# A change to a kernel

A Trainium2 kernel in raw Bass. Each change is traced through the code before it is run; then its result is given, and at the end why.

## The inputs

From the reference program:

~~~python
D_MODEL = 1024
BATCH = 1
SEQ = 256
DEPTH = 1
N_MEM = 256
GRID_W = 64
EPS = 1e-6
ATT_HEADS = 8
ATT_KV_HEADS = 2
ATT_HEAD_DIM = 64
ATT_Q_DIM = ATT_HEADS * ATT_HEAD_DIM
ATT_KV_DIM = ATT_KV_HEADS * ATT_HEAD_DIM
ATT_BLOCK = 128
ROPE_THETA = 10000.0
ROPE_PAIRS_PER_AXIS = ATT_HEAD_DIM // 4
HG_HEADS = 4
HG_HEAD_K = 128
HG_HEAD_V = 128
HG_KEY_DIM = HG_HEADS * HG_HEAD_K
HG_VAL_DIM = HG_HEADS * HG_HEAD_V
HG_CHUNK = 32
MIX_WIDTH = ATT_Q_DIM + HG_VAL_DIM
IN_SPLITS = (ATT_Q_DIM, ATT_KV_DIM, ATT_KV_DIM, HG_KEY_DIM, HG_KEY_DIM, HG_KEY_DIM, HG_VAL_DIM, HG_VAL_DIM)
N_IN = ATT_Q_DIM + 2 * ATT_KV_DIM + 3 * HG_KEY_DIM + 2 * HG_VAL_DIM
X_HEADS = 4
X_HEAD_DIM = D_MODEL // X_HEADS
D_FF = 2816
CONV_W = 3
CHUNK = 64
Q_BLOCK = 128
RMS_EPS = 1e-6
MAX_STREAM_OFFSET_CHUNKS = 512
DA_HEADS = 8
DA_HEAD_DIM = 64
DA_QK_WIDTH = DA_HEADS * 2 * DA_HEAD_DIM
DA_V_DIM = 2 * DA_HEAD_DIM
DA_V_WIDTH = DA_HEADS * DA_V_DIM
MLA_HEADS = 8
MLA_Q_RANK = 384
MLA_KV_RANK = 256
def setup_inputs(seed=0):
    out = dict(first_inputs(seed))
    for name, value in second_inputs(seed + 1).items():
        if name != "x":
            out[name + "_2"] = value
    return out
def setup_inputs(seed=0):
    import zlib
    import numpy as np
    out = dict(_drawn_inputs(seed))
    spreads = {}
    factors = {'q_norm_g': 8.0,
     'k_norm_g': 6.89,
     'conv_b': 3.45,
     'lambda_q1_2': 64.0,
     'lambda_k1_2': 5.265,
     'lambda_q2_2': 36.04,
     'lambda_k2_2': 27.048,
     'da_subln_2': 13.831,
     'q_a_norm_2': 8.0,
     'kv_a_norm_2': 4.694,
     'ln_ffn_post_2': 2.782}
    for name, (base, spread) in spreads.items():
        noise = np.random.default_rng([zlib.crc32(name.encode()), seed]).standard_normal(out[name].shape)
        drawn = base * np.exp(spread * noise) if base else spread * noise
        out[name] = jnp.asarray(drawn.astype(out[name].dtype))
    for name, factor in factors.items():
        out[name] = (out[name] * factor).astype(out[name].dtype)
    return out
~~~

## The kernel

This version passes the check below. Parts that the changes do not touch are left out, as marked.

~~~python
from contextlib import ExitStack
import numpy as np
import concourse.bass as bass
from concourse import mybir
F32 = mybir.dt.float32
F32R = mybir.dt.float32r
I32 = mybir.dt.int32
ALU = mybir.AluOpType
ACT = mybir.ActivationFunctionType
AX = mybir.AxisListType
P = 128
S = 256
# ... lines 13 to 47 left out
GAINS = ["pre_mix_g", "mem_norm_g", "pre_x_g", "pre_ffn_g", "ln_mix_pre_2", "ln_ffn_pre_2"]
# ... lines 49 to 101 left out
def build(nc, a, out):
    ctx = ExitStack()
    with ctx:
# ... lines 105 to 108 left out
        SLOTS, SLOT = 2, KT * 512
# ... lines 110 to 114 left out
        TA, TB = ([sb(n + part, [P, KT * S], F32R) for part in ("hi", "lo")] for n in ("ta", "tb"))
# ... lines 116 to 136 left out
        def pair(T, at=0, k=KT, n=S):
            return tuple(v3(part, at, k, n) for part in T)
        x = v3(XR, 0, R, D)
        rows = v3(B[0], 0, R, D)
        hT1, memT, mixT, hTx, oxT, hTf1 = pair(TA), pair(TB), pair(TA), pair(TB), pair(TA), pair(TB)
# ... lines 142 to 186 left out
        for n in GAINS:
            stats[n] = (stat(R if n in ("pre_mix_g", "mem_norm_g") else 2 * R), stat(R))
# ... lines 189 to 238 left out
        def gain_at(name):
            return COL_GAIN + KT * GAINS.index(name)
        named = {}
        def s(name):
            if name not in named:
                named[name] = sem(name)
            return named[name]
        chunks = []
        def chunk(name, w, k, c0, n):
            chunks.append((name, w[0:k * P, c0:c0 + n], k, n))
        w_in, w_in2 = a["w_in"], a["w_in_2"]
        AQ, AKV, HQ = 0, 512, 768
        chunk("hff", w_in, KT, HQ + 512, 512)
        chunk("hfb", w_in, KT, HQ + 1024, 512)
        chunk("hq", w_in, KT, HQ, 512)
        chunk("hi", w_in, KT, HQ + 1536, 512)
        chunk("aq", w_in, KT, AQ, 512)
        chunk("akv", w_in, KT, AKV, 256)
        chunk("hg", w_in, KT, HQ + 2048, 512)
        for i in range(3):
            chunk(f"xkv{i}", a["w_xkv"], KT, 512 * i, 512)
        for n in ("w_out", "w_xq", "w_xo"):
            for i in range(2):
                chunk(f"{n}{i}", a[n], KT, 512 * i, 512)
            if n == "w_out":
                chunk("xkv3", a["w_xkv"], KT, 512 * 3, 512)
        FFN1_AT = len(chunks)
        chunk("cq", w_in2, KT, 3072, Q_RANK)
        chunk("ckvr", w_in2, KT, 3072 + Q_RANK, KV_RANK + MLA_ROPE)
        for i, n in enumerate(["qa0", "qa1", "ka0", "ka1", "va0", "va1"]):
            chunk(n, w_in2, KT, 512 * i, 512)
        for i, n in enumerate(["ga0", "ga1", "gb0", "gb1"]):
            chunk(n, w_in2, KT, 3776 + 512 * i, 512)
        QCOLS = 4 * MLA_QK
        chunk("uq0", a["w_uq_2"], Q_RANK // P, 0, QCOLS)
        chunk("uq1", a["w_uq_2"], Q_RANK // P, QCOLS, QCOLS)
        chunk("ukv", a["w_ukv_2"], KV_RANK // P, 0, 2048)
        for n in ("w_proj_a_2", "w_proj_b_2", "w_o_2"):
            for i in range(2):
                chunk(f"{n}{i}", a[n], KT, 512 * i, 512)
        index = {c[0]: i for i, c in enumerate(chunks)}
        slot_of = {c[0]: (i + (i >= FFN1_AT)) % SLOTS for i, c in enumerate(chunks)}
        weights_in = [sem(f"weights_in{i}") for i in range(SLOTS)]
        slot_use, slot_before, used = {}, {}, [0] * SLOTS
# ... lines 283 to 289 stand in the diff
        def weights(name):
            _, _, k, n = chunks[index[name]]
            return v3(ring, slot_of[name] * SLOT, k, n)
        pieces, pieces_of = [], {}
        def piece(name, src, k0=0):
            pieces_of.setdefault(name, []).append(len(pieces))
            pieces.append((name, src, k0))
        T_FORM = ("hff", "hfb", "hq", "xkv0", "xkv1", "w_xq0", "w_xq1")
        for name, _, k, n in chunks:
            w = weights(name)
            if name in T_FORM:
                for c in range(0, n, P):
                    piece(name, w[:, :, c:c + P])
            elif name in ("uq0", "uq1"):
                w = w.rearrange("p k (h d) -> p k h d", d=MLA_QK)
                for i in range(2):
                    piece(name, w[:, :, 2 * i:2 * i + 2, 0:MLA_NOPE])
                piece(name, w[:, :, :, MLA_NOPE:MLA_QK])
            elif name == "ukv":
                w = w.rearrange("p k (h d) -> p k h d", d=2 * P)
                for part in (0, P):
                    for i in range(2):
                        piece(name, w[:, :, 4 * i:4 * i + 4, part:part + P])
            else:
                step_k = PIECE // n
                for k0 in range(0, k, step_k):
                    piece(name, w[:, k0:min(k0 + step_k, k), :], k0)
        POOL_LO = ("xkv2", "ga0", "ga1", "gb0", "gb1", "uq0", "uq1", "w_proj_a_20", "w_proj_a_21")
        lo_there, lo_counts = [], {"lo_dve": 0, "lo_pool": 0}
# ... lines 319 to 355 left out
        def _(pe):
# ... lines 357 to 389 left out
            def gemm_rows(name, T, part=None, readers=1):
                _, _, k, n = chunks[index[name]]
                count = len(pieces_of[name])
                lo, end = {None: (0, count), 0: (0, count // 2), 1: (count // 2, count)}[part]
                keys = [f"{name}.{r}" for r in range(R)]
                for q in range(lo, end):
# ... lines 396 to 400 left out
                    for r, key in enumerate(keys):
                        o = bank[banks.at[key][0]][:, 0:n]
                        for i in range(w[0].shape[1]):
                            tile_there(k0 + i)
                            mm = products(o, [t[:, k0 + i, r * P:(r + 1) * P] for t in T],
# ... lines 406 to 409 left out
            def cols_half(name, T, half, readers=1):
                key = f"{name}.{half}"
                for j in range(2):
# ... lines 413 to 416 left out
                    for i in range(KT):
                        tile_there(i)
                        mm = products(o, [t[:, i, :] for t in w], [t[:, i, :] for t in T], i == 0, i == KT - 1)
# ... lines 420 to 422 left out
            def turn(key, src, tiles, b, readers):
                banks.take(pe, key, b, readers)
                for j, k in enumerate(tiles):
                    for r in range(R):
                        mm = pe.transpose(bank[b][:, j * S + r * P:j * S + (r + 1) * P],
                                          src[:, r, k * P:(k + 1) * P], ident)
# ... lines 429 to 439 left out
            turn_norm("pre_mix_g")
            turned_tiles("pre_mix_g")
            for half in range(2):
                cols_half("hff", hT1, half)
            for half in range(2):
                cols_half("hfb", hT1, half)
            for half in range(2):
                cols_half("hq", hT1, half)
            turn_norm("mem_norm_g")
            def halves(T, h, head, r):
                base = T[:, head * S + r * P:head * S + (r + 1) * P]
# ... lines 451 to 485 left out
            after_level(0, (gemm_rows, "hi", hT1, 0))
            after_level(1, (gemm_rows, "hi", hT1, 1))
            after_level(2, (gemm_rows, "aq", hT1, 0))
            after_level(3, (gemm_rows, "aq", hT1, 1))
            after_level(4, (gemm_rows, "akv", hT1))
            after_level(5, (gemm_rows, "hg", hT1, 0))
            after_level(6, (gemm_rows, "hg", hT1, 1))
# ... lines 493 to 604 left out
            def ffn(f, T, norm):
# ... lines 606 to 613 left out
                def up(i, g):
                    for j in range(2):
# ... lines 616 to 621 left out
                        for c in range(2):
# ... lines 623 to 625 left out
                            for k in range(KT):
                                tile_there(k)
                                mm = products(o[:, c * S:(c + 1) * S], [t[:, k, :] for t in w],
                                              [t[:, k, :] for t in T], k == 0, k == KT - 1)
                            mm.then_inc(s(f"ffn{f}_halves"), 1)
                def down(i, g, first=False, end=False):
                    if first:
                        for m in range(4):
                            banks.take(pe, f"ffn{f}.{m}", M[m])
                    for k in range(2):
# ... lines 636 to 639 left out
                        for r in range(R):
                            for c in range(2):
                                mm = products(bank[M[2 * c + r]][:, :],
                                              [t[:, k, r * P:(r + 1) * P] for t in ffTs[f][g]],
                                              [t[:, c] for t in w], first and k == 0, end and k == 1, check=False)
                                if end and k == 1:
                                    mm.then_inc(banks.fill(f"ffn{f}.{2 * c + r}"), 1)
                        if not (end and k == 1):
# ... lines 648 to 650 left out
                down(0, 0, first=True)
# ... lines 652 to 658 left out
                down(FF_ITERS - 1, 0, end=True)
# ... lines 660 to 673 left out
            def turn_rope(name, src, done):
                pe.wait_ge(s("rope2"), done)
                for m in range(4):
                    turn(f"{name}T.{m}", src, [2 * m, 2 * m + 1], M[m], 1)
# ... lines 678 to 792 left out
                for m in range(4):
                    b = next_g()
                    turn(f"oaT.{m}", oa, [2 * m, 2 * m + 1], b, 2)
            def oa_ready():
                for m in range(4):
                    pe.wait_ge(*banks.empty(f"oaT.{m}"))
            attend("mla", MLA_HEADS, ready_mla, scores_mla, values_mla, (P, S),
                   fill=[(turn_oa, ()), (oa_ready, ())] +
                        [(gemm_rows, (f"w_proj_a_2{c}", oaT, r)) for c in range(2) for r in range(R)])
            for h in range(MLA_HEADS):
                operand(h, f"mla.o{h}")
            for c in range(2):
                gemm_rows(f"w_proj_b_2{c}", obT)
            for m in range(4):
                pe.wait_ge(s("merged"), 2 if m < 2 else 3)
                if m >= 2:
                    pe.wait_ge(s("merged_last"), 1)
                turn(f"mergedT.{m}", merged, [2 * m, 2 * m + 1], M[m], 2)
            turned_tiles("mergedT")
            for c in range(2):
                gemm_rows(f"w_o_2{c}", mergedT)
            ffn(2, hTf2, "ln_ffn_pre_2")
        @block.sync
        def _(sp):
            def load(name):
                _, w, k, n = chunks[index[name]]
                before = slot_before[name]
                if index[name] >= FFN1_AT and index[name] - SLOTS < FFN1_AT:
                    sp.wait_ge(s("ffn1_lo"), (down_half if slot_of[name] else up_half)(
# ... lines 822 to 829 stand in the diff
                        if not (isinstance(i, int) and i == 0):
                            sp.wait_ge(s(f"ffn{f}_lo"), up_half(i - 1, 2 * j + 1) + 1)
                        sp.dma_start(FFN_RAW[n], w[:, bass.ds(i * FF_STEP, FF_STEP)].rearrange("(k p) n -> p k n", p=P)
                                     ).then_inc(s(f"ffn{f}_{n}_in"), 16)
                def down_rows(i, what="down"):
                    if what == "down" and not (isinstance(i, int) and i == 0):
                        sp.wait_ge(s(f"ffn{f}_lo"), down_half(i - 1, 1) + 1)
                    sp.dma_start(FFN_RAW[what],
                                 down[bass.ds(i * FF_STEP, FF_STEP), :].rearrange("(k p) n -> p k n", p=P)
                                 ).then_inc(s(f"ffn{f}_{what}_in"), 16)
                before = chunks[:FFN1_AT] if f == 1 else chunks
                for slot in range(SLOTS):
                    name = [c[0] for c in before if slot_of[c[0]] == slot][-1]
                    sp.wait_ge(*lo_done(pieces_of[name][-1]))
                    up(0) if slot == 0 else down_rows(0)
                between()
                up(1)
                down_rows(FF_ITERS - 1, "last_down")
                with sp.Fori(2, FF_ITERS) as i:
                    up(i)
                    down_rows(i - 1)
            def row_gain(name, before=None):
                if before is not None:
                    sp.wait_ge(s(before), 4)
                sp.dma_start(ROWG[:, :], a[name].partition_broadcast(P)).then_inc(s("rowg"), 16)
            names = [c[0] for c in chunks]
            gain_before = {"aq": ("post_mix_g", None), "w_xo0": ("post_x_g", "w_out_added"),
                           "qa1": ("ln_mix_post_2", "ffn1_added")}
# ... lines 858 to 862 left out
            sp.dma_start(x, a["x"].rearrange("(r p) n -> p r n", p=P)).then_inc(s("x_in"), 16)
            for t, lo, src in COL_PARTS[0::2]:
                sp.dma_start(stage_col[t][lo:lo + src.shape[0], :], src).then_inc(s("col_in"), 16)
            load_all(names[:SLOTS])
            sp.dma_start(mem, a["mem"].rearrange("(r p) n -> p r n", p=P)).then_inc(s("mem_in"), 16)
            sp.dma_start(masks[:, :, :], a["masks"].rearrange("p (l n) -> p l n", n=P)).then_inc(s("masks_in"), 16)
# ... lines 869 to 876 left out
            for r in range(R):
                for c in range(2):
                    sp.wait_ge(s("ffn2_added"), 2 * r + c + 1)
                    sp.dma_start(o[:, r, c * 512:(c + 1) * 512], x[:, r, c * 512:(c + 1) * 512]).then_inc(s("stored"), 16)
            sp.wait_ge(s("stored"), 16 * 4)
        @block.gpsimd
        def _(pool):
# ... lines 884 to 900 left out
            def split_lo(name, first=0, end=None):
                for m in pieces_of[name][first:end]:
# ... lines 903 to 913 left out
            rstd_of("pre_mix_g")
# ... lines 915 to 943 left out
            def rstd_oa(part):
                at = part * R * DA_HEADS // 2
                q = slice(at, at + R * DA_HEADS // 2)
# ... lines 947 to 968 left out
                    pool.wait_ge(s("rope2"), 2 * (n + 1))
                    pool.tensor_copy(kr[:, r, 64:128], kr[:, r, 0:64]).then_inc(s("kr_rows"), 1)
            rstd_oa(1)
            for name in ("w_proj_a_20", "w_proj_a_21"):
                split_lo(name)
            for c in range(2):
                for r in range(R):
                    pool.wait_ge(*banks.empty(f"w_proj_a_2{c}.{r}"))
                    pool.wait_ge(s("gates"), r + 1)
                    q = slice(c * 512, (c + 1) * 512)
                    pool.tensor_tensor(merged[:, r, q], y_a[:, r, q], siga[:, r, q], ALU.mult
                                       ).then_inc(s("y_a_gated"), 1)
            for c, r in ((0, 0), (0, 1), (1, 0)):
                pool.wait_ge(s("y_a_gated"), 2 * c + r + 1)
                pool.wait_ge(*banks.empty(f"w_proj_b_2{c}.{r}"))
                m = merged[:, r, c * 512:(c + 1) * 512]
                pool.tensor_tensor(m, m, sigb[:, r, c * 512:(c + 1) * 512], ALU.add).then_inc(s("merged"), 1)
            rstd_post("w_o_2")
            rstd_post("ln_ffn_pre_2")
            rstd_post("ffn2")
        @block.scalar
        def _(act):
            act.dma_start(cst[:, :], a["tables"]).then_inc(s("const_in"), 16)
            for t, lo, src in COL_PARTS[1::2]:
                act.dma_start(stage_col[t][lo:lo + src.shape[0], :], src).then_inc(s("col_in"), 16)
            hi_at = [0]
            def ahead(upto):
                while hi_at[0] < min(upto, len(pieces)):
# ... lines 997 to 1003 stand in the diff
            def ahead_of(name, n):
                ahead(pieces_of[name][0] + n)
            def pre_norm(name, src, waits, T, gain, between, added=None, before=None, after=lambda: None):
                for w in waits:
                    act.wait_ge(*w)
                if added:
                    before()
                for r in range(R):
                    if not added:
                        act.activation(rows[:, r, :], src[:, r, :], ACT.Square,
                                       accum_out=stats[name][0][:, r:r + 1]).then_inc(s(f"{name}_sq"), 1)
                    else:
                        for c in range(2):
                            act.wait_ge(s(added), 2 * r + c + 1)
                            q = slice(c * 512, (c + 1) * 512)
                            act.activation(rows[:, r, q], src[:, r, q], ACT.Square,
                                           accum_out=stats[name][0][:, 2 * c + r:2 * c + r + 1]
                                           ).then_inc(s(f"{name}_sq"), 1)
                if added:
                    between()
                act.wait_ge(s(f"{name}_rstd"), 1)
                act.activation(rows[:, 0, :], src[:, 0, :], ACT.Copy,
                               scale=stats[name][1][:, 0:1]).then_inc(s(f"{name}_rows"), 1)
                after()
                if name == "pre_mix_g":
                    act.wait_ge(*banks.empty("cols"))
                elif not added:
                    between()
                for m in range(4):
                    key = f"{name}.{m}"
                    act.wait_ge(*banks.full(key))
                    for j in range(2):
                        k = 2 * m + j
                        i = act.activation(T[0][:, k, :], bank[M[m]][:, j * S:(j + 1) * S], ACT.Copy,
                                           scale=COL[:, gain + k:gain + k + 1])
                    i.then_inc(banks.release(key), 1)
                if name == "pre_mix_g":
                    between()
            def hi_of(key, T, m, scale=1.0):
                act.wait_ge(*banks.full(key))
# ... lines 1044 to 1050 stand in the diff
            act.activation(ropec[:, :, 0:32], ang[:, 1], ACT.Sin).then_inc(s("sincos"), 1)
            ahead_of("hff", 5)
            act.wait_ge(s("lam_dots"), 1)
            act.activation(lam_e, lam_dot, ACT.Exp).then_inc(s("lam_exp"), 1)
            ahead_of("hff", 7)
            act.wait_ge(s("lb_shift"), 2)
            act.activation(lb_e, lb_e, ACT.Exp).then_inc(s("lb_exp"), 1)
            def apply(key, dst, func):
                act.wait_ge(*banks.full(key))
                act.activation(dst, bank[banks.at[key][0]][:, 0:512], func).then_inc(banks.release(key), 1)
            for half in range(2):
                ahead_of("hff", 5 + 2 * half)
                apply(f"hff.{half}", FD[:, half * 512:(half + 1) * 512], ACT.Sigmoid)
            for half in range(2):
                ahead_of("hfb", 5 + 2 * half)
                apply(f"hfb.{half}", FD[:, NS + half * 512:NS + (half + 1) * 512], ACT.Sigmoid)
            def scan_inputs():
                for d, n in enumerate(("ff", "fb")):
                    act.wait_ge(s(f"{n}_ready"), 2)
                    for half in range(2):
                        lo = d * NS + half * 512
                        act.activation(KD[:, lo:lo + 512], FD[:, lo:lo + 512], ACT.Identity,
                                       bias=1.0, scale=-1.0).then_inc(s("k_ready"), 1)
                ahead_of("hq", 5)
                apply("hq.0", hq[:, 0:512], ACT.Silu)
                ahead_of("hq", 6)
                apply("hq.1", hq[:, 512:1024], ACT.Silu)
            pre_norm("mem_norm_g", mem, [(s("mem_in"), 16)] + [banks.full(f"pre_mix_g.{m}") for m in range(4)],
                     memT, gain_at("mem_norm_g"), scan_inputs)
# ... lines 1080 to 1132 left out
            def attend(name, units, spans, fill=(), v_every=1, limit=len(pieces)):
                turned = [u for u in range(units) if (u + 1) % v_every == 0]
                for step in range(units + 1):
                    if step < units:
                        u = step
                        act.wait_ge(s(f"{name}_max"), (1 if spans[0] == S else R) * (u + 1))
                        if u >= 4:
                            before = u - 4 if u - 4 in turned else u - 3
                            act.wait_ge(*banks.full(f"{name}.t{before}"))
# ... lines 1142 to 1177 left out
            def post(name, keys, first=0):
                for i, key in enumerate(keys, first):
# ... lines 1180 to 1183 left out
            def post_rows(name, between=lambda: None):
# ... lines 1185 to 1187 left out
                between()
# ... lines 1189 to 1191 left out
                if isinstance(n, int) and n < PIECES:
                    act.wait_ge(*used_at[m - PIECES])
                else:
                    act.wait_ge(s(f"ffn{f}_halves"), n - 2)
                act.activation(*ffn_half_io(f, c, what, part, 0), ACT.Copy).then_inc(s(f"ffn{f}_hi"), 1)
            def up_hi(f, i, q):
                what = ("gate", "val")[q // 2]
                if q % 2 == 0:
                    act.wait_ge(s(f"ffn{f}_{what}_in"), 16 * i + 16)
                n = up_half(i, q)
                ffn_half(f, n, n if isinstance(n, int) else q - 2, what, q % 2)
            def down_hi(f, i, k):
                last = isinstance(i, int) and i == FF_ITERS - 1
                if k == 0:
                    act.wait_ge(s(f"ffn{f}_last_down_in"), 16) if last else act.wait_ge(
                        s(f"ffn{f}_down_in"), 16 * i + 16)
                n = down_half(i, k)
                ffn_half(f, n, n if isinstance(n, int) else 8 + k, "last_down" if last else "down", k)
            def first_halves(f, first, end):
                for q in range(first, end):
                    up_hi(f, 0, q)
            def ffn(f, gate, val, silu):
                def body(i, g, first=False, end=False):
                    gate(i, g)
                    if not first:
                        down_hi(f, i - 1, 0)
                        down_hi(f, i - 1, 1)
                    down_hi(f, i, 0) if end else up_hi(f, i + 1, 0)
# ... lines 1220 to 1232 stand in the diff
                with act.Fori(0, (FF_ITERS - 3) // 2) as j:
                    body(2 * j + 2, 0)
                    body(2 * j + 3, 1)
                body(FF_ITERS - 1, 0, end=True)
            for m in range(2):
                hi_of(f"recT.{m}", mixT, 2 + m)
            ahead_of("w_out1", 3)
            post_rows("w_out", lambda: ahead_of("xkv3", 2))
            pre_norm("pre_x_g", x, [], hTx, gain_at("pre_x_g"), lambda: ahead_of("w_xq0", 1),
                     added="w_out_added", before=lambda: ahead_of("xkv3", 4), after=lambda: ahead_of("w_xq0", 2))
            for r in range(R):
                take_rows(f"xkv3.{r}", xv[:, r, 512:1024])
            for c in range(2):
                for half in range(2):
                    lo = (2 * c + half) * 512
                    ahead_of(f"w_xq{c}", 5 + 2 * half)
                    take_rows(f"w_xq{c}.{half}", B[2][:, lo:lo + 512], scale=X_DIM ** -0.5)
            attend("attx", X_HEADS, (S, S))
            ahead_of("w_xo1", 3)
            post_rows("w_xo")
            pre_norm("pre_ffn_g", x, [], hTf1, gain_at("pre_ffn_g"), lambda: first_halves(1, 2, 3),
                     added="w_xo_added", before=lambda: first_halves(1, 0, 2))
            def conv_middle(i, g, j):
                act.wait_ge(s("ffn1_halves"), up_half(i, 2 * j + 1) + 1)
                if j == 0 and not (isinstance(i, int) and i < 2):
                    act.wait_ge(s("ffn1_prod"), i - 1)
                for c in range(2):
                    at = j * FF_TILES + c
# ... lines 1261 to 1271 left out
            pre_norm("ln_mix_pre_2", x, [], hT2, gain_at("ln_mix_pre_2"),
                     lambda: ahead_of("cq", 3), added="ffn1_added",
                     before=lambda: ahead_of("cq", 2))
# ... lines 1275 to 1330 left out
            pre_norm("ln_ffn_pre_2", x, [], hTf2, gain_at("ln_ffn_pre_2"),
                     lambda: first_halves(2, 2, 3), added="w_o_2_added",
                     before=lambda: first_halves(2, 0, 2))
# ... lines 1334 to 1336 left out
                    act.wait_ge(s("ffn2_prod"), i - 1)
                act.activation(ffe[g], bank[G[2 * g]][:, :], ACT.Silu).then_inc(s("ffn2_silu"), 1)
            ffn(2, gate_silu, lambda i, g: None, lambda i, g: None)
            post("ffn2", [f"ffn2.{m}" for m in range(4)])
        @block.vector
        def _(dve):
            done = [0]
            def mark(ins):
                done[0] += 1
                ins.then_inc(s("dve_step"), 1)
            def own():
                dve.wait_ge(s("dve_step"), done[0])
            def step(ins):
                mark(ins)
                own()
            def psum(key, n=512):
                dve.wait_ge(*banks.full(key))
                return bank[banks.at[key][0]][:, 0:n]
            dve.tensor_copy(COL[:, :], psum("cols", COL_END)).then_inc(banks.release("cols"), 1)
            lo_at = [0]
            def ahead(upto):
                while lo_at[0] < min(upto, len(pieces)):
                    m = lo_at[0]
                    lo_at[0] += 1
                    if lo_there[m][0] != "lo_dve":
                        continue
                    dve.wait_ge(s("hi_done"), m + 1)
                    high, low = piece_pair(m)
# ... lines 1365 to 1375 stand in the diff
                    between()
                for m in range(4):
                    key = f"{name}.{m}"
                    dve.wait_ge(*banks.empty_but_last(key))
                    o = bank[M[m]]
                    for j in range(2):
                        k = 2 * m + j
                        i = dve.scalar_tensor_tensor(T[1][:, k, :], o[:, j * S:(j + 1) * S],
                                                     COL[:, gain + k:gain + k + 1], T[0][:, k, :].bitcast(F32),
                                                     ALU.mult, ALU.subtract)
                    i.then_inc(banks.release(key), 1)
                if name == "pre_mix_g":
                    between()
            def lo_of(key, T, m, gain=None):
                dve.wait_ge(*banks.empty_but_last(key))
                o = bank[banks.at[key][0]][:, :].rearrange("p (j n) -> p j n", n=S)
                high, low = (part[:, 2 * m:2 * m + 2, :] for part in T)
                if gain is None:
                    i = dve.tensor_tensor(low, o, high.bitcast(F32), ALU.subtract)
                else:
                    i = dve.scalar_tensor_tensor(low, o, gain, high.bitcast(F32), ALU.mult, ALU.subtract)
                i.then_inc(banks.release(key), 1)
            def split_out(high, low, o):
                step(dve.tensor_copy(high, o))
                return dve.tensor_tensor(low, o, high.bitcast(F32), ALU.subtract)
            dve.wait_ge(*banks.empty("cols"))
            raw = COL[:, COL_LB:COL_LB + 16].rearrange("p (d l h) -> p d l h", d=2, l=2)
            e = lb_e.rearrange("p (d l h) -> p d l h", d=2, l=2)
            two = "p (d h) -> p d h"
            step(dve.tensor_tensor(lb_max.rearrange(two, d=2), raw[:, :, 0], raw[:, :, 1], ALU.max))
# ... lines 1406 to 1412 stand in the diff
            dve.wait_ge(s("pos_in"), 16)
            dve.wait_ge(s("const_in"), 16)
            posf = stat(R)
            step(dve.tensor_copy(posf, posi[:, :]))
            for r in range(R):
                mark(dve.tensor_scalar(ang[:, 3, r, :], cst[:, C_INV:C_INV + 32], posf[:, r:r + 1], None, ALU.mult))
            own()
            step(dve.tensor_scalar(ang[:, 2], ang[:, 3], 1.0 / (2 * PI), ROUND, ALU.mult, ALU.add))
            step(dve.tensor_scalar(ang[:, 2], ang[:, 2], ROUND, None, ALU.subtract))
            turns = ang[:, 2].rearrange("p r d -> p (r d)")
            full = ang[:, 3].rearrange("p r d -> p (r d)")
            for part in (TURN1, TURN2, TURN3):
                step(dve.scalar_tensor_tensor(full, turns, -part, full, ALU.mult, ALU.add))
            dve.tensor_scalar(ang[:, 0], ang[:, 3], 3.1415925, -3.1415925, ALU.min, ALU.max).then_inc(s("angles"), 1)
            step(dve.tensor_scalar(ang[:, 1], ang[:, 3], PI / 2, None, ALU.add))
            step(dve.tensor_scalar(ang[:, 2], ang[:, 1], PI, -2 * PI, ALU.is_gt, ALU.mult))
            step(dve.tensor_tensor(ang[:, 1], ang[:, 1], ang[:, 2], ALU.add))
            dve.tensor_scalar(ang[:, 1], ang[:, 1], 3.1415925, -3.1415925, ALU.min, ALU.max).then_inc(s("angles"), 1)
            ahead_of("hfb", 1)
            dve.wait_ge(s("lam_in"), 64)
            for i in range(2):
                mark(dve.tensor_tensor(lamv[:, 2 * i, :], lamv[:, 2 * i, :], lamv[:, 2 * i + 1, :], ALU.mult))
            own()
            dve.tensor_reduce(lam_dot, lamv[:, 0:4:2, :], AX.X, ALU.add).then_inc(s("lam_dots"), 1)
            ahead_of("hfb", 3)
            dve.wait_ge(s("lb_exp"), 1)
            step(dve.tensor_tensor(lb_max.rearrange(two, d=2), e[:, :, 0], e[:, :, 1], ALU.add))
            step(dve.reciprocal(lb_max, lb_max))
# ... lines 1441 to 1460 left out
            pre_norm("mem_norm_g", mem, memT, gain_at("mem_norm_g"), lambda: None, scan_inputs)
            def keep_level(n):
                for b in range(2):
                    key = f"level{n}.{b}"
                    src = psum(key).rearrange("p (b n) -> p b n", n=P)
                    if n == 0 or n == LEVELS:
                        dst = (Adiag if n == 0 else Aoff)[:, 4 * b:4 * b + 4, :]
                        dve.tensor_copy(dst, src).then_inc(banks.release(key), 1)
                    else:
                        dve.wait_ge(*banks.empty(f"level{n - 1}.{b}"))
                        dve.copy_predicated(Adiag[:, 4 * b:4 * b + 4, :],
                                            masks[:, n - 1:n, :].bitcast(I32).to_broadcast([P, 4, P]),
                                            src).then_inc(banks.release(key), 1)
# ... lines 1474 to 1559 left out
            def attend(name, units, spans, take, fill=(), v_every=1):
                turned = [u for u in range(units) if (u + 1) % v_every == 0]
                for n in range(units + 2):
                    if 1 <= n <= units:
# ... lines 1564 to 1572 left out
                        elif u % 2 == 1:
                            first = [probs[:, (u - 1) % 4, r * S:r * S + spans[r]] for r in range(R)]
                            d0 = ssum[name][:, R * (u - 1):R * u]
                            mark(dve.tensor_scalar(d, d, lam, None, ALU.mult))
                            for r in range(R):
                                mark(dve.tensor_scalar(first[r], first[r], d0[:, r:r + 1], None, ALU.mult))
                            own()
                            for r in range(R):
                                i = dve.scalar_tensor_tensor(p[r], p[r], d[:, r:r + 1], first[r], ALU.mult, ALU.add)
# ... lines 1582 to 1610 left out
            def residual(name, keys, loads):
                dve.wait_ge(s("rowg"), 16 * loads)
                for i, key in enumerate(keys):
                    c, r = i // 2, i % 2
                    q = slice(c * 512, (c + 1) * 512)
# ... lines 1616 to 1618 left out
                for r in range(R):
                    for c in range(2):
                        dve.wait_ge(*banks.empty(keys[2 * c + r]))
                        q = slice(c * 512, (c + 1) * 512)
# ... lines 1623 to 1628 left out
            pre_norm("pre_x_g", x, hTx, gain_at("pre_x_g"),
# ... lines 1630 to 1641 left out
            def up_lo(f, i, q):
                n = up_half(i, q)
                ffn_half(f, n, n if isinstance(n, int) else q - 2, ("gate", "val")[q // 2], q % 2)
            def down_lo(f, i, k):
                last = isinstance(i, int) and i == FF_ITERS - 1
                n = down_half(i, k)
                ffn_half(f, n, n if isinstance(n, int) else 8 + k, "last_down" if last else "down", k)
            def first_halves(f, first, end):
                for q in range(first, end):
                    up_lo(f, 0, q)
            def ffn_out(f, i, g, val, waits):
                for w in waits:
                    dve.wait_ge(*w)
                dve.tensor_tensor(ffprod[g], val, ffe[g], ALU.mult).then_inc(s(f"ffn{f}_prod"), 1)
                if not (isinstance(i, int) and i < 2):
                    dve.wait_ge(s(f"ffn{f}_halves"), 6 * i - 2)
                high, low = (t.rearrange("p a b -> p (a b)") for t in ffTs[f][g])
                dve.wait_ge(s(f"ffn{f}_prod"), i + 1)
                dve.tensor_copy(high, ffprod[g]).then_inc(s(f"ffn{f}_T_hi"), 1)
                dve.wait_ge(s(f"ffn{f}_T_hi"), i + 1)
                dve.tensor_tensor(low, ffprod[g], high.bitcast(F32), ALU.subtract).then_inc(s(f"ffn{f}_T"), 1)
            def ffn(f, gate, val, product):
                def body(i, g, first=False, end=False):
                    if not first:
                        down_lo(f, i - 1, 0)
                    gate(i, g)
                    if not first:
                        down_lo(f, i - 1, 1)
                    down_lo(f, i, 0) if end else up_lo(f, i + 1, 0)
# ... lines 1671 to 1683 stand in the diff
                with dve.Fori(0, (FF_ITERS - 3) // 2) as j:
                    body(2 * j + 2, 0)
                    body(2 * j + 3, 1)
                body(FF_ITERS - 1, 0, end=True)
            pre_norm("pre_ffn_g", x, hTf1, gain_at("pre_ffn_g"), lambda: first_halves(1, 0, 1), lambda: first_halves(1, 1, 3))
            def conv_taps(i, g, j):
                done_sem = s(("ffn1_gate", "ffn1_conv")[j])
                for last in range(2):
                    for c in range(2):
                        t = 2 * j + c
                        u = bank[G[2 * g + j]][:, c * S:(c + 1) * S]
                        w = COL[:, bass.ds(i * 2 + (COL_CONVW + 2 * last * 2 * FF_TILES + j * FF_TILES + c), 1)]
                        if last == 0:
                            dve.wait_ge(s("ffn1_mid"), i * 4 + 2 * j + 2)
                            dst, src = conv[g][:, t, 1:S], u[:, 0:S - 1]
                            tap_sem = s("ffn1_tap")
                        else:
                            dve.wait_ge(s("ffn1_tap"), i * 4 + t + 1)
                            dst, src = conv[g][:, t, 0:S - 1], u[:, 1:S]
                            tap_sem = done_sem
                        dve.scalar_tensor_tensor(dst, src, w, dst, ALU.mult, ALU.add).then_inc(tap_sem, 1)
            def conv_out(i, g):
                ffn_out(1, i, g, conv[g][:, 2:4, :].rearrange("p a b -> p (a b)"),
                        [(s("ffn1_silu"), i + 1), (s("ffn1_conv"), i * 2 + 2)])
            ffn(1, lambda i, g: conv_taps(i, g, 0), lambda i, g: conv_taps(i, g, 1), conv_out)
            residual("ffn1", [f"ffn1.{m}" for m in range(4)], 3)
            pre_norm("ln_mix_pre_2", x, hT2, gain_at("ln_mix_pre_2"),
                     lambda: ahead_of("cq", 1), lambda: ahead_of("cq", 3))
# ... lines 1712 to 1754 left out
            def take_gained(key, T, tiles, gain):
                o = psum(key, S * len(tiles))
                for j, k in enumerate(tiles):
                    mark(dve.tensor_scalar(T[0][:, k, :], o[:, j * S:(j + 1) * S], COL[:, gain + k:gain + k + 1],
                                           None, ALU.mult))
                own()
                for j, k in enumerate(tiles):
                    i = dve.scalar_tensor_tensor(T[1][:, k, :], o[:, j * S:(j + 1) * S],
                                                 COL[:, gain + k:gain + k + 1], T[0][:, k, :].bitcast(F32),
# ... lines 1764 to 1812 left out
            for c in range(2):
# ... lines 1814 to 1816 left out
                for r in range(R):
                    q = slice(c * 512, (c + 1) * 512)
# ... lines 1819 to 1829 left out
            pre_norm("ln_ffn_pre_2", x, hTf2, gain_at("ln_ffn_pre_2"),
# ... lines 1831 to 1836 left out
INPUTS = [
    "x", "mem", "pre_mix_g", "w_in", "q_norm_g", "k_norm_g", "hg_lb", "hg_out_norm_g", "w_out", "pre_x_g",
# ... lines 1839 to 1859 left out
~~~

## The check

Each version is built for the chip and then run in the instruction-level simulator with its race detector on. The run must end, and the outputs must be finite and agree with the reference within bounds. A version can fail by a data race, a semaphore race, a deadlock, NaN or inf, wrong values, a read of memory that it has not written, or a refusal by the build. The simulator fills memory that was never written with NaN and refuses most reads of bytes that still belong to an earlier tile. The race detector takes semaphore waits and drains, with what follows from them, as order. Queue order serves between TensorE's matmuls and transposes, except in the row-tile case below; on another engine it does not order a compute instruction's write after an earlier compute instruction's read, whatever the distance. It also counts as data races, when nothing orders them, two engines on one PSUM bank and 32-partition quadrant, reads included; two matmuls from different row tiles of one tiling mode into one bank and quadrant; and two Pool instructions in which different Q7 cores both read or both write the same 16 partitions, the cores being counted from each operand's start partition. A wait on an engine's compute instruction covers its earlier compute instructions. Most reads of SBUF or PSUM bytes last written under another tensor's name are refused, padding included.

## Change 1, to the kernel above

~~~diff
--- before.py
+++ after.py
@@ -283,7 +283,7 @@
         last = [None] * SLOTS
         for c in chunks:
             slot = slot_of[c[0]]
-            used[slot] += 1
+            used[slot] += 2 if c[0] == chunks[0][0] else 1
             slot_use[c[0]] = used[slot]
             slot_before[c[0]] = last[slot]
             last[slot] = c[0]
@@ -822,8 +822,11 @@
                         FF_ITERS - 1, 1 if slot_of[name] else 3) + 1)
                 elif before is not None:
                     sp.wait_ge(*lo_done(pieces_of[before][-1]))
-                sp.dma_start(weights(name), w.rearrange("(k p) n -> p k n", p=P)
-                             ).then_inc(weights_in[slot_of[name]], 16)
+                parts = 2 if name == chunks[0][0] else 1
+                for h in range(parts):
+                    q = slice(h * n // parts, (h + 1) * n // parts)
+                    sp.dma_start(weights(name)[:, :, q], w[:, q].rearrange("(k p) n -> p k n", p=P)
+                                 ).then_inc(weights_in[slot_of[name]], 16)
             def load_ffn(f, gate, val, down, between):
                 def up(i):
                     for j, (n, w) in enumerate((("gate", gate), ("val", val))):
@@ -997,7 +1000,7 @@
                     m = hi_at[0]
                     hi_at[0] += 1
                     name, src, _ = pieces[m]
-                    act.wait_ge(weights_in[slot_of[name]], 16 * slot_use[name])
+                    act.wait_ge(weights_in[slot_of[name]], 16 if m < 2 else 16 * slot_use[name])
                     if m >= PIECES:
                         act.wait_ge(*pair_free(m, FFN1_PIECE, s("ffn1_halves")))
                     act.activation(piece_pair(m)[0], src, ACT.Copy).then_inc(s("hi_done"), 1)
@@ -1044,7 +1047,7 @@
                 act.activation(T[0][:, 2 * m:2 * m + 2, :], bank[banks.at[key][0]][:, :].rearrange(
                     "p (j n) -> p j n", n=S), ACT.Copy, scale=scale).then_inc(banks.release(key), 1)
             pre_norm("pre_mix_g", x, [(s("x_in"), 16)], hT1, gain_at("pre_mix_g"),
-                     lambda: ahead_of("hff", 3))
+                     lambda: ahead_of("hff", 3), after=lambda: ahead_of("hff", 1))
             ahead_of("hff", 4)
             act.wait_ge(s("angles"), 2)
             act.activation(ropes[:, :, 0:32], ang[:, 0], ACT.Sin).then_inc(s("sincos"), 1)
@@ -1220,13 +1223,12 @@
                     if first:
                         up_hi(f, i + 1, 1)
                     val(i, g)
-                    if not first:
-                        down_hi(f, i, 1) if end else up_hi(f, i + 1, 1)
+                    if not first and not end:
+                        up_hi(f, i + 1, 1)
                     if not end:
                         up_hi(f, i + 1, 2)
                     silu(i, g)
-                    if not end:
-                        up_hi(f, i + 1, 3)
+                    down_hi(f, i, 1) if end else up_hi(f, i + 1, 3)
                 up_hi(f, 0, 3)
                 body(0, 0, first=True)
                 body(1, 1)
@@ -1365,11 +1367,12 @@
                     dve.tensor_tensor(low, pieces[m][1], high.bitcast(F32), ALU.subtract).then_inc(s("lo_dve"), 1)
             def ahead_of(name, n):
                 ahead(pieces_of[name][0] + n)
-            def pre_norm(name, src, T, gain, before, between):
+            def pre_norm(name, src, T, gain, before, between, after=lambda: None):
                 before()
                 dve.wait_ge(s(f"{name}_rstd"), 1)
                 dve.tensor_scalar(rows[:, 1, :], src[:, 1, :], stats[name][1][:, 1:2], None,
                                   ALU.mult).then_inc(s(f"{name}_rows"), 1)
+                after()
                 if name == "pre_mix_g":
                     dve.wait_ge(*banks.empty("cols"))
                 else:
@@ -1406,7 +1409,8 @@
             for l in range(2):
                 dve.tensor_tensor(e[:, :, l], raw[:, :, l], lb_max.rearrange(two, d=2),
                                   ALU.subtract).then_inc(s("lb_shift"), 1)
-            pre_norm("pre_mix_g", x, hT1, gain_at("pre_mix_g"), lambda: None, lambda: ahead_of("hff", 3))
+            pre_norm("pre_mix_g", x, hT1, gain_at("pre_mix_g"), lambda: None, lambda: ahead_of("hff", 3),
+                     after=lambda: ahead_of("hff", 1))
             ahead_of("hff", 4)
             dve.wait_ge(s("const_in"), 16)
             dve.tensor_copy(mask_rows[0:1, :], cst[0:1, C_QROW:C_QROW + 2 * P]).then_inc(s("mask_ready"), 1)
@@ -1671,13 +1675,12 @@
                     if first:
                         up_lo(f, i + 1, 1)
                     val(i, g)
-                    if not first:
-                        down_lo(f, i, 1) if end else up_lo(f, i + 1, 1)
+                    if not first and not end:
+                        up_lo(f, i + 1, 1)
                     if not end:
                         up_lo(f, i + 1, 2)
                     product(i, g)
-                    if not end:
-                        up_lo(f, i + 1, 3)
+                    down_lo(f, i, 1) if end else up_lo(f, i + 1, 3)
                 up_lo(f, 0, 3)
                 body(0, 0, first=True)
                 body(1, 1)
~~~

### Trace

1. The hunks, in order.
   - `used[slot] += 2 if c[0] == chunks[0][0] else 1`: `slot_use` numbers for the slot that holds "hff".
   - `load`: the "hff" load becomes two DMAs of 256 columns each, both adding 16 to `weights_in[slot_of[name]]`.
   - ACT `ahead`: the wait becomes `16 if m < 2 else 16 * slot_use[name]`.
   - ACT `pre_norm("pre_mix_g", ...)` gains `after=lambda: ahead_of("hff", 1)`.
   - ACT `ffn` body: the end iteration's `down_hi(f, i, 1)` moves behind `silu`.
   - DVE `pre_norm` gains a parameter `after`, run after the rows instruction.
   - DVE's `pre_mix_g` call passes `ahead_of("hff", 1)`.
   - DVE `ffn` body: `down_lo(f, i, 1)` moves behind `product`.

2. Slot counts. `chunks[0]` is "hff" and `SLOTS` is 2. `FFN1_AT` is far above 0, so `slot_of["hff"]` is (0 + 0) % 2 = 0; "hfb" is slot 1 and "hq" slot 0. Now `used[0]` is 2 after "hff", so `slot_use["hff"]` = 2, a total of 32. "hq" gets 3, hence a wait for 48. The DMAs on slot 0 deliver 16 + 16, then 16 for "hq": 48. Slot 1 is unchanged: "hfb" at 16. Each later chunk of slot 0 is one higher in both count and supply, so no wait starves.

3. Shapes of the split load. `weights("hff")` is [128, 8, 512]. For h = 0 the slice is 0:256, for h = 1 it is 256:512. The source `w[:, q]` is [1024, 256], rearranged to [128, 8, 256]. Destination and source agree, the last dim is contiguous, and partitions come from dim 0 alone. The two destinations are disjoint, so there is no overlap of writes. For every other chunk `parts` is 1 and `q` is 0:n, the old access.

4. Which pieces lie in which half? "hff" is in `T_FORM`, so its pieces are `w[:, :, c:c + P]` for c = 0, 128, 256, 384, numbered m = 0 to 3. Pieces 0 and 1 cover columns 0:256, the first DMA's range. Pieces 2 and 3 cover the second's and wait for 32. The intent of `16 if m < 2` is thus that the first DMA alone completes before pieces 0 and 1 are read.

5. Does the value 16 on `weights_in[0]` mean that the first DMA has completed? In `load`, the loop issues
   `sp.dma_start(weights(name)[:, :, q], ...).then_inc(weights_in[slot_of[name]], 16)`
   for h = 0 and at once for h = 1. No `sp.wait_ge` stands between them. For "hff" `slot_before` is None, so neither branch above waits either. Both DMAs are therefore in flight on one semaphore.

   The Trainium skill's DMA page says that completion is not FIFO per issuing engine, and that two DMAs in flight sharing one semaphore can let an intermediate wait pass before the earlier one has fully landed, because the later one's increments fill the count. Each DMA here spans 128 partitions, so up to 16 engines post a +1 each. Ten from h = 0 and six from h = 1 make 16, and so does all of h = 1 alone.

   So `act.wait_ge(weights_in[0], 16)` can be met by increments of either DMA. It orders ACT's Copy of `w[:, :, 0:128]` after neither in particular. Nothing else orders it: the other waits before piece 0 are `x_in`, `pre_mix_g_rstd` and the like. `x_in` comes from a DMA issued earlier on the SP queue, and that says nothing about "hff".

6. Is the same pattern in the printed code otherwise avoided? `stored` is waited at 64 after four DMAs, the full count. `lam_in` is waited at 64. The slot semaphores otherwise have one load at a time, because the next load of a slot waits on `lo_done(pieces_of[before][-1])`, which follows ACT's wait for the previous count. `gate_in` and `val_in` loads from i = 1 on wait on `ffn{f}_lo` of the previous trip. So the wait at 16 with 32 outstanding is new, and no line closes it.

7. Consequence as data: the ACT read of piece 0 and its `hi_done` increment may run with bytes of columns 0:256 not yet landed. That is a read unordered with a DMA write, so a data race could be reported too. Its origin is the ambiguous semaphore value: a wait which different increments can meet. On a simulated order where h = 0 happens to land first, the values would be right, so wrong values or a read of NaN are not certain.

8. The early conversion and deadlock. ACT's `after` runs `ahead(1)`, converting m = 0 after its rows instruction and before `banks.empty("cols")`. It waits only on the weights. `m >= PIECES` is false at m = 0 unless `PIECES` is 0, so no `pair_free`. DVE's `ahead(1)` waits `hi_done` >= 1 if piece 0 belongs to `lo_dve`; ACT supplies it after its own rows, which need `pre_mix_g_rstd` from Pool. DVE's wait for `rstd` stands earlier in the same function, and the copy releasing "cols" precedes it all. ACT's `banks.empty("cols")` is therefore met with no dependence on DVE's `after`. No cycle. The later `ahead_of("hff", 3)` continues from index 1, as `hi_at` and `lo_at` persist.

9. Does DVE's piece 0 read its source soundly? `dve.wait_ge(s("hi_done"), m + 1)` makes it follow ACT's Copy, so it inherits whatever ACT's wait gave, including the flaw of step 5.

10. FFN body, ACT. Trip 0 (first): gate, `up_hi(1, 0)`, `up_hi(1, 1)`, val, `up_hi(1, 2)`, silu, `up_hi(1, 3)`: unchanged. A middle trip: the same tail, with `up_hi(i + 1, 1)` after val, as before. End: `down_hi(i, 0)`, val, silu, `down_hi(i, 1)`; formerly `down_hi(i, 1)` stood before silu. The order of increments of `ffn{f}_hi` is the same, so its numbering holds.

11. Can the end order block? ACT's `silu` needs PE's up halves or the conv steps, none of which needs the last down half. DVE's `product` waits for silu and for `ffn{f}_halves` >= 6i - 2; it formerly followed `down_lo(f, i, 1)`, now precedes it. `down_lo(i, 1)` needs `down_hi(i, 1)`, which ACT issues after silu without waiting on product. PE's `down(FF_ITERS - 1, 0, end=True)` takes k = 0 then k = 1 and meets both. The bodies of `ffn_half` in part are left out, but their waits and counts are not changed. No cycle appears in what is printed.

12. Weighing. The slot counts, shapes, early `after` calls and FFN reordering hold. The wait for 16 on a semaphore with two unordered 16-increments outstanding does not. It is present on every schedule as an ambiguous wait, at the first "hff" piece, before anything else that is new; the unordered read of the weights is its follow-on. The forecast is that the race detector reports a semaphore race on `weights_in[0]`.

Verdict before the run: it fails with a semaphore race (chance of passing: 8 in 100).

### Result

The version failed with a semaphore race.

~~~text
SemaphoreRace: Activation (I-5344) waits for semaphore $116 weights_in0 >= 16, which can be met by SP (I-4845) (incremented it to 16) and also by SP (I-4846) (incremented it to 32): on hardware the wait may pass after either.
~~~

## Trying a fix

Step 5 found this fault: Activation's wait for `weights_in0` >= 16 is met by either half of "hff", SP I-4845 or I-4846. This repair is to tell the halves apart without serialising them: a separate semaphore for the first, leaving the slot semaphore one "hff" increment and `slot_use` 1.

~~~diff
--- before.py
+++ after.py
@@ -284,5 +284,5 @@
         for c in chunks:
             slot = slot_of[c[0]]
-            used[slot] += 2 if c[0] == chunks[0][0] else 1
+            used[slot] += 1
             slot_use[c[0]] = used[slot]
             slot_before[c[0]] = last[slot]
@@ -826,6 +826,7 @@
                 for h in range(parts):
                     q = slice(h * n // parts, (h + 1) * n // parts)
+                    landed = s("hff_head_in") if h + 1 < parts else weights_in[slot_of[name]]
                     sp.dma_start(weights(name)[:, :, q], w[:, q].rearrange("(k p) n -> p k n", p=P)
-                                 ).then_inc(weights_in[slot_of[name]], 16)
+                                 ).then_inc(landed, 16)
             def load_ffn(f, gate, val, down, between):
                 def up(i):
@@ -1001,5 +1002,6 @@
                     hi_at[0] += 1
                     name, src, _ = pieces[m]
-                    act.wait_ge(weights_in[slot_of[name]], 16 if m < 2 else 16 * slot_use[name])
+                    act.wait_ge(*((s("hff_head_in"), 16) if m < 2 else
+                                  (weights_in[slot_of[name]], 16 * slot_use[name])))
                     if m >= PIECES:
                         act.wait_ge(*pair_free(m, FFN1_PIECE, s("ffn1_halves")))
~~~

Pieces 0 and 1 wait for the only DMA on `hff_head_in`, pieces 2 and 3 for the only "hff" DMA on `weights_in[0]`. "hq" reaches 32 there, and its load still follows the last "hff" piece, so counts agree and one load at a time remains. The new risks are one more semaphore, a left-out wait on the slot semaphore that meant all of "hff", and a fault in the early conversion or the FFN order that the first message hid. These are small. Chance of passing: 87 in 100.

The patched version passed the check.

The run confirms that the two halves are told apart and that the early conversions and the FFN order pass with them; no hunk was tested alone, and the patched version was not run on a chip. The patch cures the fault: each wait has one DMA that can meet it, and both halves stay in flight together. It gives up only the doubled count in `slot_use` and spends one more semaphore.

## Why change 1 failed

The deciding rule is on the Trainium skill's DMA page: completion is not FIFO per issuing engine, and two DMAs in flight on one semaphore can fill each other's count. Before the change "hff" was one DMA, and each later load of a slot waited on `lo_done` of the chunk before it or, for the first `SLOTS` chunks from `FFN1_AT` on, on `ffn1_lo`. A chip would be exposed too: ACT's Copy of columns 0:128 or 128:256 could read bytes not yet landed (not run).

The trace in hindsight. Step 5 decided it. The counts of step 2 recount well for the failing version: 32 for "hff", 48 for "hq", 16 for "hfb"; in the patched version slot 0 is back at 16 and 32. Step 11 rested partly on left-out lines of `ffn_half`; step 8 took Pool's `pre_mix_g_rstd` and the bank keys on trust. The patched version keeps the early conversions and the FFN reordering and passed, which settles both for the check. Step 7 left a data race possible; the run reported the semaphore race. Step 6 was too wide in one point: the first `SLOTS` chunks from `FFN1_AT` on wait on `ffn1_lo` and not on `lo_done`. The loads of a slot still come one at a time there, since `load_ffn` waits on `lo_done` of the slot's last chunk before it.

To carry over. When several DMAs, such as the parts of one load, add to one semaphore, check that no wait asks for a partial count of it while more than one is in flight. A part that is awaited early needs its own semaphore, or the later part must be ordered after that wait or after the earlier part's completion.
